# A change to a kernel

A Trainium2 kernel in Tile. Each change is traced through the code before it is run; then its result is given, and at the end why.

## The inputs

From the reference program:

~~~python
D_MODEL = 2048
BATCH = 1
SEQ = 256
DEPTH = 1
DEC_BATCH = 8
DEC_SEQ = 1
PAST_LEN = 2048
PAGE_SIZE = 128
HEAD_DIM = 64
ATT_WIDTH = D_MODEL // 2
N_Q_HEADS = ATT_WIDTH // HEAD_DIM
N_KV_HEADS = 4
GQA_GROUP = N_Q_HEADS // N_KV_HEADS
KV_WIDTH = N_KV_HEADS * HEAD_DIM
RWKV_WIDTH = D_MODEL - ATT_WIDTH
RWKV_HEADS = RWKV_WIDTH // HEAD_DIM
WINDOW = 128
BLOCK = 128
N_BUCKETS = 32
MAX_DISTANCE = 128
DECAY_LORA = 64
AAA_LORA = 64
GATE_LORA = 128
D_FF = 5504
ATT_COLS = ATT_WIDTH + 2 * KV_WIDTH
SHIFT_COLS = 3 * RWKV_WIDTH + DECAY_LORA + AAA_LORA + GATE_LORA
IN_COLS = ATT_COLS + SHIFT_COLS
RMS_EPS = 1e-5
GN_EPS = 64e-5
FFN_RES = 0.5
kernel_name = "hymba_swa_sink_rwkv7_macaron_step"
~~~

The reference program's inputs, by name, type and shape:

~~~text
x_prompt: float32 [1, 256, 2048]
x_sample: float32 [8, 1, 2048]
cache_k: float32 [1, 8, 128, 4, 64]
cache_v: float32 [1, 8, 128, 4, 64]
state_wkv: float32 [1, 8, 16, 64, 64]
state_shift: float32 [1, 8, 3328]
rel_bias: float32 [32, 16]
ffn1_norm: float32 [1, 2048]
ffn1_w_gate: float32 [1, 2048, 5504]
ffn1_w_up: float32 [1, 2048, 5504]
ffn1_w_down: float32 [1, 5504, 2048]
mix_norm: float32 [1, 2048]
w_in: float32 [1, 2048, 4864]
attn_sinks: float32 [1, 16]
shift_mu: float32 [1, 3328]
decay_w0: float32 [1, 1024]
decay_w2: float32 [1, 64, 1024]
aaa_a0: float32 [1, 1024]
aaa_a2: float32 [1, 64, 1024]
gate_g2: float32 [1, 128, 1024]
key_k: float32 [1, 1024]
key_a: float32 [1, 1024]
bonus_r_k: float32 [1, 16, 64]
ln_x_w: float32 [1, 1024]
ln_x_b: float32 [1, 1024]
w_out: float32 [1, 2048, 2048]
ffn2_norm: float32 [1, 2048]
ffn2_w_gate: float32 [1, 2048, 5504]
ffn2_w_up: float32 [1, 2048, 5504]
ffn2_w_down: float32 [1, 5504, 2048]
final_norm: float32 [2048]
~~~

## The kernel

This version passes the check below. Parts that the changes do not touch are left out, as marked.

~~~python
import math
from contextlib import ExitStack, nullcontext
import numpy as np
import concourse.bass as bass
import concourse.tile as tile
from concourse import mybir
F32 = mybir.dt.float32
F32R = mybir.dt.float32r
AF = mybir.ActivationFunctionType
ALU = mybir.AluOpType
AX = mybir.AxisListType
P = 128
NP = 256
NB = 8
T = NP + NB
D = 2048
KD = 16
FF = 5504
NF = 43
NPAIR = 8
NSH = 26
NIN = 38
HALF = (slice(0, 64), slice(64, 128))
PARTS = [8, 7, 7, 7, 7, 7]
BATCH = [2, 2, 2, 2]
CH, NRAW, NHL = 4, 6, 4
NACC, NM = 3, 5
NH, NQ, NT, NLD = 16, 8, 16, 8
ROW = 320
NWARM = 11
NGM, NKR, NUV, NTT, NBT = 10, 5, 3, 2, 5
LAG = (8, 8, 5, 8)
P1 = (1, 3, 1, 1)
P2 = (2, 4, 1, 1)
TURN = 4
HOP = 3
NSTEP = 3
DWAIT = (11, 13, 13, 7)
PW = (2, 1, 3, 3, 9)
PZ = (2, 4, 2, 4)
PX = (1, 2, 1, 1)
DL = 2
XA = 3
ROWS = ((0, 96), (96, 96), (192, 72))
ALPHA = math.exp(-0.5)
LKV = 26
AHEAD = [*range(3, 20), *range(26, 30)]
SEQ = [('b', 0), ('b', 1), ('b', 2), ('kv', 0), ('kv', 1), ('kv', 2), ('kv', 3), ('q', 0), ('q', 1), ('q', 2), ('q', 3), ('b', 3), ('q', 4), ('q', 5), ('q', 6), ('q', 7)]
PASS = [[0, 1, 2, 3], [8, 9, 10, 11, 12, 13, 14, 15], [4, 5, 6, 7]]
VG1, VGM, VG2, VGF = 0, 16, 32, 48
VMU, VKK, VKA, VA0, VW0, VRK, VLW, VLB, VSK, VSD = 64, 90, 98, 106, 114, 122, 130, 138, 146, 162
NVEC = 163
CID, CBO, CCM, CMK = 0, 128, 256, 384
def body(tc, I, O):
    nc = tc.nc
    V, A, G, TE, SP = nc.vector, nc.scalar, nc.gpsimd, nc.tensor, nc.sync
    cnt = [0]
    big = [None]
    def uid(s):
        cnt[0] += 1
        return f"{s}{cnt[0]}"
    def tt(e, out, a, b, op):
        return e.tensor_tensor(out=out, in0=a, in1=b, op=op)
    def stt(out, a, s, b, op0, op1):
        return V.scalar_tensor_tensor(out=out, in0=a, scalar=s, in1=b, op0=op0, op1=op1)
    def ts(e, out, a, s1, op0, s2=None, op1=None):
        k = {} if op1 is None else dict(op1=op1)
        e.tensor_scalar(out=out, in0=a, scalar1=s1, scalar2=s2, op0=op0, **k)
    def act(out, in_, f, **k):
        return A.activation(out=out, in_=in_, func=f, **k)
    def bc(ap, shape):
        return ap.broadcast_to(list(shape))
    def mm(out, lhsT, rhs, start=True, stop=True, **k):
        return TE.matmul(out, lhsT, rhs, start=start, stop=stop, **k)
    def behind(i):
        tc.add_manual_dep(i.ins, big[0].ins.name, mybir.DependencyInfo(mybir.DependencyClass.NoSync, mybir.DependencyReason.SCHED_ONLY))
        return i
    tasks = []
    def tick(hold=()):
        for g in list(tasks):
            if g not in hold and next(g, tasks) is tasks:
                tasks.remove(g)
    def drain(only, hold=()):
        while any(g in only for g in tasks):
            tick(hold)
    def spawn(g):
        tasks.append(g)
        return g
    def pause(n):
        for _ in range(n):
            yield
    with ExitStack() as ctx:
        cp = ctx.enter_context(tc.tile_pool(name="cp", bufs=1))
        sp = ctx.enter_context(tc.tile_pool(name="sp", bufs=1))
        wp = ctx.enter_context(tc.tile_pool(name="wp", bufs=1))
        pp = ctx.enter_context(tc.tile_pool(name="pp", bufs=1, space=bass.MemoryType.PSUM))
        dp = ctx.enter_context(tc.tile_pool(name="dp", bufs=1, space=bass.MemoryType.DRAM))
        cur = [None]
        def blk(tag, n, dt=F32):
            t = sp.tile([P, n * ROW + (16 if tag == "e" else 0)], dt, tag=tag, bufs=1, name=uid(tag))
            return [t[:, j * ROW:j * ROW + T] for j in range(n)]
        def pairs(*rows):
            return [(t[j], t[j - 1]) for t in rows for j in range(len(t) - 1, 0, -2)]
        def tmp(shape=(P, T), dt=F32):
            pool, n = cur[0]
            return pool.tile(list(shape), dt, tag="t", bufs=n, name=uid("t"))
        def acc():
            return pp.tile([P, 512], F32, tag="acc", bufs=NACC, name=uid("acc"))
        def mp():
            return pp.tile([P, 512], F32, tag="m", bufs=NM, name=uid("m"))
        def chunk(src, n, e, ahead=True):
            w = n * P
            with tc.high_priority() if ahead else nullcontext():
                raw = wp.tile([P, CH * P], F32, tag="raw", bufs=NRAW, name=uid("raw"))
                hi = wp.tile([P, CH * P], F32R, tag="hi", bufs=NHL, name=uid("hi"))
                lo = wp.tile([P, CH * P], F32R, tag="lo", bufs=NHL, name=uid("lo"))
                SP.dma_start(raw[:, :w], src)
                A.copy(hi[:, :w], raw[:, :w])
                tt(e, lo[:, :w], raw[:, :w], hi[:, :w].bitcast(F32), ALU.subtract)
            return hi, lo
        def gemm(ps, src, xs, step=None, rng=None, ahead=True, ready=None, kept=None):
            n = len(xs)
            for k0 in range(0, n, CH):
                k1 = min(n, k0 + CH)
                if rng and k0 not in rng:
                    continue
                hi, lo = kept if kept and k1 == n else ready or chunk(src[:, k0 * P:k1 * P], k1 - k0, V, ahead)
                for k in range(k0, k1):
                    xh, xl = xs[k]
# ... lines 130 to 135 left out
        vec = cp.tile([P, NVEC], F32, name="vec")
        C = cp.tile([P, 512], F32, name="C")
        ss = cp.tile([P, NSH, NB], F32, name="ss")
        ones = cp.tile([P, P], F32, name="ones")
        G.memset(ones, 1.0)
        eps = cp.tile([P, 2], F32, name="eps")
# ... lines 142 to 147 left out
        def vc(i):
            return vec[:, i:i + 1]
        class Norm:
            def __init__(self, col, to=None, sq=None, most=2, gains=None):
                self.gains = vec[:, col:col + KD] if gains is None else gains
                self.most, self.xs, self.sums = most, [], [[], []]
                self.to, self.sq, self.free = to, sq, []
            def split(self, x, pin=False):
                k = len(self.xs)
                g = self.gains[:, k:k + 1]
                hi, lo = self.to[k]
                keep = tc.keep_in_program_order if pin else lambda i: i
                ins = keep(act(hi, x, AF.Copy, scale=g))
                keep(stt(lo, x, g, hi.bitcast(F32), ALU.mult, ALU.subtract))
                self.xs.append((hi, lo))
                return ins
            def square(self, x, e=0, pin=False):
                if not (self.sums[0] or self.sums[1] or self.free):
                    self.free = list(self.sq)
                sq = self.free.pop(0)
                keep = tc.keep_in_program_order if pin else lambda i: i
                if e:
                    keep(tt(V, sq, x, x, ALU.mult))
                else:
                    keep(act(sq, x, AF.Square))
                self.sums[e].append(sq)
# ... lines 174 to 178 left out
            def rstd(self, r):
                ps = mp()
                p = self.sums[0] + self.sums[1]
                for i, q in enumerate(p):
                    mm(ps[:, :T], ones, q, i == 0, i == len(p) - 1)
                act(r, ps[:, :T], AF.Sqrt, scale=1.0 / D, bias=eps[:, 0:1])
                V.reciprocal(r, r)
                return r
        def early(pi):
            keep = tc.keep_in_program_order
            if pi == 1:
                keep(A.dma_start(vec, I["vec"]))
                keep(A.dma_start(C, I["cst"]))
                keep(A.dma_start(ss, I["shs"]))
        copies = [(n, c, b) for n, c in (("ks", "ck"), ("vs", "cv")) for b in range(NB)]
        def copy_one():
            n, c, b = copies.pop()
            tc.keep_in_program_order(A.dma_start(O[n][b, 0:127, :], I[c][b, 1:128, :]))
        def hblock(nf):
            h = cur[0][0].tile([P, max(PARTS), 2, ROW], F32R, tag="h", bufs=2, name=uid("h"))
            return [(h[:, k, 1, :T], h[:, k, 0, :T]) for k in reversed(range(nf))]
        def ffn(nrm, xr, gu, dn, nxt, load, begin=None, side=None, ready=None, end=None):
            rstd = None
            f0 = 0
            for pi, nf in enumerate(PARTS):
# ... lines 204 to 208 left out
                if first:
# ... lines 210 to 213 left out
                    for k0 in range(0, KD, CH):
# ... lines 215 to 217 left out
                        for i, ps in enumerate(banks):
                            with tc.issue_after(at.ins) if begin and k0 == 0 < i else nullcontext():
                                gemm(ps, gu[i // 2, i % 2], xs, rng=(k0,), ahead=False, ready=ready)
                            ready = None
                            if i >= len(banks) - CH and k0 + CH < KD:
                                load(k0 + CH + i - len(banks) + CH)
                    for f in range(n0):
                        raw = [tmp(), tmp()]
                        V.tensor_copy(raw[0], banks[2 * f][:, :T])
                        A.copy(raw[1], banks[2 * f + 1][:, :T])
                        late.append((f, *raw))
                for f in range(f0 + n0 if first else f0, f0 + nf):
                    pgu = [acc(), acc()]
                    if first and f == n0:
                        sq = iter(range(KD))
                        def step():
                            for k in [x for _, x in zip(range(2), sq)]:
                                nrm.square(xr[k], k % 2, True)
                    else:
                        step = None
                    if begin and pi and copies:
# ... lines 239 to 247 left out
                    now = [late.pop()]
                    for _ in range(len(late) if last else min(len(late), 2 if first and f == n0 + 1 else 1)):
                        now.append(late.pop(0))
                    for j, pg, pu in now:
                        E = V if last else G
# ... lines 253 to 259 left out
                        hi, lo = hs[j - f0]
                        A.copy(hi, u)
                        tt(E, lo, u, hi.bitcast(F32), ALU.subtract)
                if pi == len(PARTS) - 1:
                    nrm.xs = None
# ... lines 265 to 274 left out
        def split_early(fp):
# ... lines 276 to 278 left out
            while todo or raw or parts:
                if parts:
                    to, both = parts.pop()
                    for d, x in zip(to, both):
                        keep(SP.dma_start(d, x.bitcast(F32) if len(d.shape) == 2 else x.bitcast(F32).rearrange("p (k c) -> p k c", k=2)))
                if raw:
                    to, x = raw.pop()
                    hi, lo = (fp.tile([P, CH * P], F32R, tag=n, bufs=2, name=uid(n)) for n in ("eh", "el"))
                    keep(A.copy(hi, x))
                    keep(tt(V, lo, x, hi.bitcast(F32), ALU.subtract))
                    parts.append((to, (hi, lo)))
                if todo:
                    src, to = todo.pop(0)
                    x = fp.tile([P, CH * P], F32, tag="er", bufs=2, name=uid("er"))
                    keep(SP.dma_start(x, src))
                    raw.append((to, x))
                yield
        def first_ffn(n2):
            def load(k0):
                return n1.split(xr[k0], True)
            def nxt(o):
                n2.split(xr[o])
                n2.square(xr[o])
                A.dma_start(xsp[o], xr[o])
            with tc.tile_pool(name="f1", bufs=1) as fp:
                cur[0] = (fp, NH)
                x0 = fp.tile([P, KD + T], F32, name="x0")
# ... lines 306 to 311 left out
                for e, j0, j1 in ((A, 1, 2), (SP, 2, 4)):
                    xg = fp.tile([P, j1 - j0, T], F32, name=uid("x"))
                    e.dma_start(xg, I["xT"][:, j0:j1, :])
                    xr += [xg[:, j] for j in range(j1 - j0)]
                def more(q):
                    xg = fp.tile([P, 4, T], F32, tag="x", bufs=3, name=uid("x"))
                    tc.keep_in_program_order(A.dma_start(xg, I["xT"][:, q * 4:q * 4 + 4, :]))
                    xr.extend(xg[:, j] for j in range(4))
# ... lines 320 to 322 left out
        def dec_state(fp, XR):
# ... lines 324 to 326 left out
            def bj(i):
                return bc(XR[:, i:i + 1, :], shp)
            for k in range(64 // n):
                r = slice(k * n, k * n + n)
                S, t1, t2 = (fp.tile(list(shp), F32, tag="sd", bufs=9, name=uid("sd")) for _ in range(3))
                SP.dma_start(S, I["st"][:, r, :])
                yield
                keep(tt(V, t1, bc(XR[:, 3, r].unsqueeze(2), shp), bj(4), ALU.mult))
                keep(tt(V, S, S, bj(1), ALU.mult))
                keep(tt(V, t2, bc(XR[:, 0, r].unsqueeze(2), shp), bj(2), ALU.mult))
                keep(tt(V, S, S, t2, ALU.subtract))
                keep(tt(V, S, S, t1, ALU.add))
                yield
                SP.dma_start(O["wkvs"][:, r, :], S)
        def mixing(n2, n3, XD, XR):
            with tc.tile_pool(name="mx", bufs=1) as mx:
                cur[0] = (mx, NT)
                return mixing_body(mx, n2, n3, XD, XR)
        def mixing_body(mx, n2, n3, XD, XR):
            def fix(shape, name):
                return mx.tile(list(shape), F32, name=name)
            def ring(shape, tag, bufs):
                return mx.tile(list(shape), F32, tag=tag, bufs=bufs, name=uid(tag))
            def load(src, shape):
                t = ring(shape, "ld", NLD)
                SP.dma_start(t, src)
                return t
            ident, bo, cm = C[:, CID:CID + P], C[:, CBO:CBO + P], C[:, CCM:CCM + P]
            msk = C[:, CMK:CMK + P]
            keep = fix((P, NP), "keep")
            G.memset(keep, 1.0)
            G.memset(keep.rearrange("p (c t) -> p c t", c=4)[:, :, 0:1], 0.0)
# ... lines 359 to 361 left out
            PJ = [fix((P, 268), f"pj{i}") for i in range(3)]
# ... lines 363 to 377 left out
            scr = [dp.tile([BATCH[b] * 16, 1024], F32, tag=f"sa{b}", name=f"sa{b}") for b in range(nbat)]
# ... lines 379 to 381 left out
            def fetch(i):
                if i >= len(AHEAD):
                    return
                if not early:
                    early[None] = sp.tile([P, 8 * ROW], F32, tag="o", bufs=1, name=uid("o"))
                x = early[None][:, 16 + i % 2 * 8 * P:16 + (i % 2 + 1) * 8 * P]
                with tc.high_priority():
                    SP.dma_start(x.rearrange("p (e c) -> p e c", e=2), kept[i])
                early[AHEAD[i]] = [x[:, e * CH * P:(e + 1) * CH * P].bitcast(F32R) for e in range(2)]
            def win(t):
                ps = acc()
                if t + 1 == AHEAD[0] or t in AHEAD:
                    fetch(AHEAD.index(t) + 1 if t in AHEAD else 0)
                gemm(ps, I["win"][t], n2.xs, tick, kept=early.get(t))
                if not have[0]:
                    n2.rstd(rs)
                    have[0] = True
                return ps
            def shifted(t, d):
                ps = win(t)
                pj = PJ[t % 3]
                with tc.high_priority():
                    tt(V, pj[:, 1:1 + T], ps[:, :T], rs, ALU.mult)
                G.tensor_copy(shc[:, t, :], pj[:, NP:NP + NB + 1])
                act(d[:, :NP], pj[:, 0:NP], AF.Copy, scale=vc(VMU + t))
                A.copy(d[:, NP:], ss[:, t, :])
                stt(d, pj[:, 1:1 + T], nmu[:, t:t + 1], d, ALU.mult, ALU.add)
                return d
            lor = blk("e", 2, F32R)
            gate = [mx.tile([P, T], F32R, name=f"gate{i}") for i in range(2)]
            def parts(src):
                return [load(src[:, e], (P, 256)).bitcast(F32R) for e in range(2)]
            class Batch:
                pass
            def c4(x):
                return x[:, :NP].rearrange("p (c t) -> p c t", c=4)
            def prep(p, bt, k, xrr, xk, xv):
                lw = parts(low[:, p])
# ... lines 420 to 434 left out
                W, Wi = tmp((P, 4, 65)), tmp((P, 4, 64))
                V.tensor_tensor_scan(Wi.rearrange("p c t -> p (c t)"), keep, sg[:, :NP], 0.0, ALU.mult, ALU.add)
                G.memset(W[:, :, 0:1], 1.0)
                act(W[:, :, 1:65], Wi, AF.Exp, scale=-ALPHA)
                act(Wi, Wi, AF.Exp, scale=ALPHA)
                tc.keep_in_program_order(act(XD[:, 1, p, :], sg[:, NP:T], AF.Exp, scale=-ALPHA))
                G.tensor_copy(wc[:, p, :], W[:, :, 64])
                yield from pause(PW[1])
# ... lines 443 to 450 left out
                BK, KR = ring((P, 4, 3, 64), "bk", 2), ring((P, 3, 4, 64), "kr", NKR)
# ... lines 452 to 456 left out
                tt(V, BK[:, :, 1, :], c4(kx), Wi, ALU.mult)
                ts(G, XD[:, 6, p, :], kk[:, NP:T], 0.5, ALU.mult)
                for i, src in ((2, b), (3, xv), (4, kx), (5, xrr)):
                    G.tensor_copy(XD[:, i, p, :], src[:, NP:T])
                dq = rk[:, T:].rearrange("p (s b) -> p s b", s=2)
                tt(G, XD[:, 7, p, :], XD[:, 1, p, :], XD[:, 5, p, :], ALU.mult)
                tt(G, dq, XD[:, 2:5:2, p, :], bc(XD[:, 5:6, p, :], (P, 2, NB)), ALU.mult)
                vp = mp()
                for tb in range(2):
                    TE.transpose(vp[:, tb * P:(tb + 1) * P], xv[:, tb * P:(tb + 1) * P], ident)
                for e in range(2):
                    for h in range(2):
                        A.copy(bt.UV[HALF[1 - h], e:4:2, k, HALF[h]],
                               vp[HALF[e], :256].rearrange("p (c t) -> p c t", c=2)[:, :, HALF[h]])
                yield from pause(PW[2])
# ... lines 472 to 475 left out
                tt(V, bv, bps[:, :T], xv, ALU.mult)
                A.copy(rk[:, T:], bps[:, T:T + 2 * NB])
                bt.near += 1
                yield from pause(PX[0])
                while bt.near < bt.n:
                    yield
                gps = [mp(), mp()]
                for c in range(4):
                    for h in range(2):
                        r = HALF[h]
                        mm(gps[h][:, c * P:(c + 1) * P], BK[r, c, h:h + 2, :], KR[r, 0:2, c, :])
                for h in range(2):
                    gm = ring((P, 4, P), "gm", NGM)
                    bt.Gm[k][h] = gm
                    tt(V, gm, gps[h].rearrange("p (c t) -> p c t", c=4), bc(msk.unsqueeze(1), (P, 4, P)), ALU.mult)
                    for blk in range(2):
                        x = blk * 32
                        SP.dma_start(
                            scr[bt.i].rearrange("(h b k c) (s t) -> h b k s c t", h=2, b=2, c=4, s=32)[h, blk, k],
                            gm[h * 64 + x:h * 64 + x + 32, :, x:x + 32])
                    if h:
                        st = [load(I["sT"][p, :, 4 * i:4 * i + 4], (P, 4, 64)) for i in range(2)]
                    yield
                kp = mp()
                for tb in range(2):
                    TE.transpose(kp[:, tb * P:(tb + 1) * P], KR[:, 0, 2 * tb:2 * tb + 2, :], ident)
                for e in range(2):
                    for h in range(2):
                        A.copy(KR[HALF[h], 0, e:4:2, :],
                               kp[HALF[e], :256].rearrange("p (c t) -> p c t", c=2)[:, :, HALF[h]])
                bp = mp()
                for c in range(4):
                    TE.transpose(bp[:, c * P:(c + 1) * P], BK[:, c, 0:2, :], ident)
                bp = bp.rearrange("p (c t) -> p c t", c=4)
                BT = ring((P, 4, P), "BT", NBT)
                A.copy(BT[:, :, HALF[0]], bp[:, :, HALF[0]])
                for h in range(2):
                    A.copy(BT[HALF[h], :, HALF[1]], bp[HALF[1 - h], :, HALF[1]])
                bt.BT[k] = BT
                yield from pause(PX[1])
                gv, dps = mp(), mp()
                for i in range(NB):
                    c, g = i // 2, i % 2
                    for h in range(2):
                        r, o = HALF[h], HALF[1 - h]
                        mm(dps[r, 2 * i:2 * i + 2], st[i // 4][r, i % 4, :], XD[r, 6:8, p, i])
                        if h == g:
                            mm(gv[r, c * 64:c * 64 + 64], bt.Gm[k][h][o, c, 0:64], bt.UV[o, c, k, r])
                A.copy(KR[:, 2], gv[:, :256].rearrange("p (c t) -> p c t", c=4))
                dv = dps[:, 0:16].rearrange("p (b s) -> p s b", s=2)
                A.copy(XD[:, 0, p, :], dv[:, 0])
                tt(G, dq, dq, XD[:, 0:4:3, p, :], ALU.mult)
                tt(V, dq[:, 0], dv[:, 1], dq[:, 0], ALU.subtract)
                tt(G, XD[:, 7, p, :], dq[:, 0], dq[:, 1], ALU.add)
                yield
                bt.left -= 1
            def newbatch(i):
                bt = Batch()
                n = BATCH[i]
                bt.i, bt.n, bt.left, bt.p0, bt.near = i, n, n, sum(BATCH[:i]), 0
                bt.KR, bt.bv = [None] * n, [None] * n
                bt.Gm = [[None, None] for _ in range(n)]
                bt.BT = [None] * n
                bt.UV = ring((P, 4, n, P), "uv", NUV)
                return bt
            def chain(bt):
                n = bt.n
                while bt.left:
                    yield
                nr = n * 16
                ng = P // nr
                nj = 32 // ng
                X = ring((ng * nr, 32, 32), "X", 1)
                Y = ring((ng * nr, nj, 32), "Xt", 1)
                SP.dma_start(X.rearrange("p s t -> p (s t)"), bc(scr[bt.i].unsqueeze(1), (nr, ng, 1024)))
                for g in range(ng):
                    SP.dma_start(Y.rearrange("(r g) j t -> g r j t", g=ng)[g],
                                 scr[bt.i].rearrange("r (j g t) -> g r j t", g=ng, t=32)[g])
                TT = ring((P, n * 4, 64), "TT", NTT)
                for h in range(2):
                    G.memset(TT[h * 64 + 32:h * 64 + 64, :, 0:32], 0.0)
                yield from pause(DWAIT[bt.i])
                for s in range(1, 31):
                    m, w = -(-s // ng), 31 - s
                    t = ring((ng * nr, m, w), "st", 2)
                    shp = (ng * nr, m, w)
                    keep = behind if s == 1 else lambda i: i
                    keep(tt(V, t, bc(X[:, s:s + 1, s + 1:], shp), bc(Y[:, :m, s:s + 1], shp), ALU.mult))
                    tt(V, Y[:, :m, s + 1:], Y[:, :m, s + 1:], t, ALU.add)
                    if s % NSTEP == 0:
                        yield
                YT = X[:, 0:nj, :]
                V.transpose(YT, Y)
                W, PT = ring((P, n, 3, 64), "W", 1), ring((P, n, 3, 64), "PT", 1)
                TN = PT.rearrange("p k c t -> p (k c t)")[:, :n * 128].rearrange("p (m t) -> p m t", t=32)
                tt(V, TN.rearrange("p m (j g) -> p m j g", g=ng), YT.rearrange("p j (m g) -> p m j g", g=ng),
                   bc(unit.rearrange("p (j g) -> p j g", g=ng).unsqueeze(1), (P, n * 4, nj, ng)), ALU.add)
                V.transpose(TT[:, :, 32:64], TN)
                for h in range(2):
                    x = h * 64
                    V.transpose(TT[x:x + 32, :, 0:32], TN[x:x + 32])
                yield from pause(LAG[bt.i])
                ps = mp()
                for k in range(n):
                    for c in range(4):
                        for h in range(2):
                            j = k * 4 + c
                            mm(ps[h * 64 + 32:h * 64 + 64, j * 32:j * 32 + 32],
                               bt.Gm[k][h][h * 64:h * 64 + 32, c, 32:64], TN[h * 64:h * 64 + 32, j, :])
                zs = W.rearrange("p k c t -> p (k c t)")[:, :n * 128].rearrange("p (m t) -> p m t", t=32)
                for h in range(2):
                    r = slice(h * 64 + 32, h * 64 + 64)
                    A.copy(zs[r], ps[r, :n * P].rearrange("p (c t) -> p c t", t=32))
                yield from pause(PZ[bt.i])
                ps = mp()
                for j in range(4 * n):
                    for h in range(2):
                        r = slice(h * 64 + 32, h * 64 + 64)
                        mm(ps[h * 64:h * 64 + 32, j * 32:j * 32 + 32], zs[r, j, :], TT[r, j, 32:64])
                for h in range(2):
                    r = slice(h * 64, h * 64 + 32)
                    A.copy(TT[r, :, 32:64], ps[r, :n * P].rearrange("p (c t) -> p c t", t=32))
                yield from pause(P1[bt.i])
                uv = bt.UV
                N = ring((P, n, 4, 64), "N", 1)
                ub, wb = mp(), mp()
                for k in range(n):
                    for c in range(4):
                        x = (k * 4 + c) * 64
                        for h in range(2):
                            r, o = HALF[h], HALF[1 - h]
                            mm(ub[o, x:x + 64], TT[r, k * 4 + c, :], bt.KR[k][r, 2, c, :])
                            if c:
                                mm(wb[r, x:x + 64], TT[r, k * 4 + c, :], bt.KR[k][r, 0, c, :])
                v = wb[:, :n * 256].rearrange("p (k c t) -> p k c t", k=n, c=4)
                A.copy(W, v[:, :, 1:4, :])
                v = ub[:, :n * 256].rearrange("p (k c t) -> p c k t", k=n, c=4)
                for h in range(2):
                    (A.copy, V.tensor_copy)[h](uv[HALF[h], :, :, HALF[h]], v[HALF[1 - h]])
                yield from pause(P2[bt.i])
                pb, gb = mp(), mp()
                for k in range(n):
                    for c in range(1, 4):
                        x = (k * 3 + c - 1) * 64
                        for h in range(2):
                            r, o = HALF[h], HALF[1 - h]
                            mm(pb[o, x:x + 64], W[r, k, c - 1, :], bt.BT[k][r, c, r])
                            mm(gb[r, x:x + 64], W[r, k, c - 1, :], bt.Gm[k][h][r, c, 64:128])
                v = pb[:, :n * 192].rearrange("p (k c t) -> p k c t", k=n, c=3)
                for h in range(2):
                    r = HALF[h]
                    tt(V, PT[r], v[HALF[1 - h]], bc(ident[r, r].unsqueeze(1).unsqueeze(1), (64, n, 3, 64)), ALU.add)
                v = gb[:, :n * 192].rearrange("p (k c t) -> p k c t", k=n, c=3)
                for k in range(n):
                    tt(V, bt.KR[k][:, 1, 1:4, :], v[:, k], bt.KR[k][:, 1, 1:4, :], ALU.add)
                pN, pY = mp(), mp()
                for k in range(n):
                    for c in range(4):
# ... lines 634 to 637 left out
                for k in range(n):
                    for c in range(4):
                        x = (k * 4 + c) * 64
                        for h in range(2):
                            mm(pY[HALF[1 - h], x:x + 64], bt.Gm[k][h][:, c, 64:128], uv[:, c, k, HALF[h]],
                               k + c == 0, c == 0, skip_group_check=True)
                tt(V, N, pN[:, :n * 256].rearrange("p (k c t) -> p k c t", k=n, c=4),
                   bc(wc[:, bt.p0:bt.p0 + n, :].unsqueeze(3), (P, n, 4, 64)), ALU.mult)
                yield from pause(PX[3])
                S = N[:, :, 0, :]
                for c in range(1, 4):
# ... lines 649 to 658 left out
                    S = Sn
# ... lines 660 to 667 left out
            def turned():
                yield from pause(TURN)
                ps, xt = mp(), mp()
                for i in range(5):
                    TE.transpose((ps, xt)[i > 3][0:64, i % 4 * P:i % 4 * P + P], XD[:, i, :, :], ident)
                yield
                for h in range(2):
                    A.copy(XR[HALF[h], 0:4], ps[0:64].rearrange("p (c t) -> p c t", c=4)[:, :, HALF[h]])
                    A.copy(XR[HALF[h], 4], xt[0:64, HALF[h]])
                yield
            def gnorm(bt, pY, N, g2s):
                n = bt.n
                n4, nd = 4 * n, n * NB
                y, yc = (x.rearrange("p (s t) -> p s t", t=64) for x in (pY[:, :n * NP], N.rearrange("p k c t -> p (k c t)")))
                yd = XD[:, 7, bt.p0:bt.p0 + n, :].rearrange("p k b -> p (k b)")
                r = ring((P, n4 + nd), "yr", 1)
                m = r[:, :n4]
                V.tensor_reduce(out=m, in_=y, op=ALU.add, axis=AX.X)
                stt(yc, bc(m.unsqueeze(2), (P, n4, 64)), -1.0 / 64, y, ALU.mult, ALU.add)
                dps = mp()
                mm(dps[:, :nd], cm, yd)
                sq = ring((P, n * NP + nd), "ysq", 1)
                act(sq[:, n * NP:], dps[:, :nd], AF.Square)
                act(sq[:, :n * NP], yc.rearrange("p s t -> p (s t)"), AF.Square)
                yield from pause(PW[3])
                mm(dps[:, nd:2 * nd], bo, sq[:, n * NP:])
                act(r[:, n4:], dps[:, nd:2 * nd], AF.Sqrt, scale=1.0 / 64, bias=eps[:, 1:2])
                V.tensor_reduce(out=m, in_=sq[:, :n * NP].rearrange("p (s t) -> p s t", t=64), op=ALU.add, axis=AX.X)
                act(m, m, AF.Sqrt, scale=1.0 / 64, bias=eps[:, 1:2])
                V.reciprocal(r, r)
                tt(V, yc, yc, bc(m.unsqueeze(2), (P, n4, 64)), ALU.mult)
                tt(V, sq[:, :nd], dps[:, :nd], r[:, n4:], ALU.mult)
                yield from pause(HOP)
                tp = mp()
# ... lines 702 to 704 left out
                for k in range(n):
# ... lines 706 to 710 left out
                    mm(gp[:, :T], g2s[1][:, c], gate[0], False, True)
                    o4, b4 = (x[:, :NP].rearrange("p (q e t) -> p q e t", q=2, e=2) for x in (o, bt.bv[k]))
                    t4 = tp[:, k * NP:(k + 1) * NP].rearrange("p (q g t) -> p q g t", q=2, g=2)
                    for e in range(2):
                        for h in range(2):
                            r = HALF[h]
                            stt(o4[r, :, e, :], t4[HALF[e], :, 1 - h, :], vc(VLW + p)[r], b4[r, :, e, :], ALU.mult, ALU.add)
                    stt(o[:, NP:], sq[:, k * NB:(k + 1) * NB], vc(VLW + p), bt.bv[k][:, NP:], ALU.mult, ALU.add)
                    stt(o, o, vc(VLB + p), gp[:, :T], ALU.add, ALU.mult)
                    mixed[p] = o
            kT, Vt = [None] * 2, [None] * 2
            dkv = fix((P, 2, 2, NB), "dkv")
            kvn = [None] * 2
            def kvtask(w, p, xs):
                for h in range(2):
                    r = HALF[h]
                    A.dma_start(O[("kp", "vp")[w]][p, r], xs[h % len(xs)][r, P:NP])
                    G.tensor_copy(dkv[r, w, p, :], xs[h % len(xs)][r, NP:T])
                yield
                x = xs[0]
                tp = mp()
                TE.transpose(tp[0:8, 256:384], dkv[:, w, p, :], ident)
                if w:
                    for tb in range(2):
                        TE.transpose(tp[:, tb * P:(tb + 1) * P], x[:, tb * P:(tb + 1) * P], ident)
                    Vt[p] = kvb[4 + p][:, :256].rearrange("p (c t) -> p c t", c=2)
                    A.copy(Vt[p], tp[:, :256].rearrange("p (c t) -> p c t", c=2))
                if p == 0:
                    kvn[w] = tmp((8, 256))
                A.copy(kvn[w][:, p * P:(p + 1) * P], tp[0:8, 256:384])
                if p:
                    A.dma_start(O[("ks", "vs")[w]][:, 127, :], kvn[w])
            def softmax(s, mxv, sinks, n):
                nm, sm, es = (ring((P, 4), "st" + x, 6) for x in "abc")
                ts(V, nm[:, :n], mxv[:, :n], -1.0, ALU.mult)
                for j in range(n):
# ... lines 747 to 752 left out
                for j in range(n):
                    if j < 2:
                        ts(V, s[j], s[j], sm[:, j:j + 1], ALU.mult)
                    else:
                        act(s[j], s[j], AF.Copy, scale=sm[:, j:j + 1])
            def attend(t, q):
                p = t // 4
                G.tensor_copy(qd[:, p, :, t % 4], q[:, NP:T])
                bs = [load(I["bias"][(2 * p + h) * 4 + t % 4], (P, 256)) for h in range(2)]
                yield
                spp = [mp(), mp()]
                hold = lambda i: i
                for a, b, n in ((0, P, NP), (NP, 0, P)):
                    for h in (1, 0):
                        r = HALF[h]
                        hold(mm(spp[h][:, a:a + n], q[r, b:b + P], kT[p][r, 0:n]))
                        hold = tc.keep_in_program_order
                sc = [(tmp((P, 256)), tmp((P, P))) for h in range(2)]
                mxv = ring((P, 4), "mxv", 6)
                for h, sps in enumerate(spp):
                    s1, s0 = sc[h]
                    head = (2 * p + h) * 4 + t % 4
                    for s, a, b, j in ((s1, sps[:, 0:256], bs[h], 0), (s0, sps[:, 256:384], bs[h][:, P:256], 1)):
                        V.tensor_tensor_reduce(out=s, in0=a, in1=b, op0=ALU.add, op1=ALU.max, scale=1.0,
                                               scalar=vc(VSK + head), accum_out=mxv[:, 2 * h + j:2 * h + j + 1])
                softmax([x for y in sc for x in y], mxv, [vc(VSK + (2 * p + h) * 4 + t % 4) for h in range(2)], 4)
                yield
                yield from pause(PW[4])
                for s1, s0 in sc:
                    tp = mp()
                    TE.transpose(tp[:, 0:P], s0, ident)
                    TE.transpose(tp[:, P:2 * P], s1[:, 0:P], ident)
                    TE.transpose(tp[:, 2 * P:3 * P], s1[:, P:256], ident)
                    A.copy(s1, tp[:, 0:256])
                    V.tensor_copy(s0, tp[:, 256:384])
                yield
                pt = sc
                op = mp()
                hold = lambda i: i
                for i, a in ((0, 0), (1, P)):
                    for h in (1, 0):
                        r = HALF[h]
                        hold(mm(op[r, a:NP], Vt[p][:, i, r], pt[h][i], i == 0, i == 1))
                        hold = tc.keep_in_program_order
                A.copy(q[:, :NP], op[:, :NP])
                mixed[8 + t] = q
            sd = fix((P, P), "sd")
            odv = [None]
            qbs = [fix((P, NB, 2, 4), f"qb{p}") for p in range(2)]
            def dec_scores(p):
                yield
                qb = qbs[p]
                G.memset(qb, 0.0)
                for h in range(2):
                    r = HALF[h]
                    G.tensor_copy(qb[r, :, h, :], qd[r, p])
                for b in range(0, NB, 4):
                    kcs = [load(I["kc"][p, b // 2 + i], (P, 2, P)) for i in range(2)]
                    yield from pause(DL)
                    if b == 0:
                        sps = mp()
                        sv = sps[:, :64].rearrange("p (h x) -> p h x", h=2)
                    for j in range(4):
                        x = (b + j) * 4
                        for r in HALF:
                            mm(sv[r, :, x:x + 4], kcs[j // 2][:, j % 2, r], qb[:, b + j])
                A.copy(sd.rearrange("p (h x) -> p h x", h=2)[:, :, p * 32:p * 32 + 32], sv)
            def dec_attend(att, scores):
                while any(g in tasks for g in scores):
                    yield
                st = sd
                pr = qbs[0].rearrange("p b h i -> p (b h i)").rearrange("p (a b i) -> p a b i", a=2, i=4)
                for p in range(2):
                    tt(G, pr[:, p], qd[:, p], bc(dkv[:, 0, p, :].unsqueeze(2), (P, NB, 4)), ALU.mult)
                yield
                s2 = mp()
                TE.transpose(s2[:, 0:P], st, ident)
                for h in range(2):
                    r = HALF[h]
# ... lines 832 to 842 left out
                TE.transpose(tp[:, 0:P], s[:, 0:P], ident)
                pt = sd
                A.copy(pt, tp[:, 0:P])
                pn = mp()
                mm(pn[:, 0:P], ones, dg)
# ... lines 848 to 855 left out
                op = mp()
                ov, pv = (x[:, :P].rearrange("p (h x) -> p h x", h=2) for x in (op, pt))
                cvs = [load(I["cv"][b], (P, 256)) for b in range(2)]
                yield
# ... lines 860 to 876 left out
            for r, x in zip(HALF, lor):
                A.copy(x[0:64], la[r])
                tt(V, x[64:128], la[r], x[0:64].bitcast(F32), ALU.subtract)
            sgl = shifted(1, tmp())
            act(sgl, sgl, AF.Tanh, scale=0.5)
            ts(G, sgl, sgl, 0.5, ALU.mult, 0.5, ALU.add)
            A.copy(gate[0], sgl)
            tt(V, gate[1], sgl, gate[0].bitcast(F32), ALU.subtract)
            bat, att, bts, scores = [], [], [], []
            ob = None
            for kind, i in SEQ:
# ... lines 888 to 897 left out
                elif kind == "kv":
                    w, p = i // 2, i % 2
                    ps = win(LKV + i)
                    if w:
                        xs = (tmp(),)
                        with tc.high_priority():
                            tt(V, xs[0], ps[:, :T], rs, ALU.mult)
                    else:
                        xs = (kvb[p],)
                        kT[p] = xs[0]
                        with tc.high_priority():
                            tt(V, xs[0], ps[:, :T], rs, ALU.mult)
                    spawn(kvtask(w, p, xs))
                else:
                    ps = win(LKV + 4 + i)
                    ob = ob or blk("o", 8)
# ... lines 914 to 923 left out
            for o in range(XA):
                SP.dma_start(xr[o], xsp[o])
            def split(i, to):
                hi, lo = to
                n = T if i < 8 else NP
                A.copy(hi[:, :n], mixed[i][:, :n])
                tt((G, V)[i % 2], lo[:, :n], mixed[i][:, :n], hi[:, :n].bitcast(F32), ALU.subtract)
                mixed[i] = (hi, lo)
            def need(ks):
                return [g for i, g in enumerate(bat) if any(k // 2 == i for k in ks)] + (att[:8] if max(ks) > 7 else [])
            k0 = 0
            late = []
            more = blk("e", 2, F32R)
            n3.to = pairs(blk("y", 8, F32R))
            for pi, ks in enumerate(PASS):
                drain(need(ks))
                if ks[0] > 7:
                    late.append(blk("kv", 6, F32R))
                to = pairs(*(late + [xs4[1], more] if ks[0] > 7 else xs4[:1]))
                with tc.high_priority():
                    for k, t in zip(ks, to):
                        split(k, t)
                if ks[0] > 7:
                    drain(att)
                    with tc.high_priority():
                        for k in ks:
                            hi, lo = mixed[k]
                            src = odv[0][:, (k - 8) // 4, :, k % 4]
                            A.copy(hi[:, NP:], src)
                            tt((G, V)[k % 2], lo[:, NP:], src, hi[:, NP:].bitcast(F32), ALU.subtract)
                for o in range(KD):
                    if not pi and o + XA < KD:
# ... lines 956 to 965 left out
            drain(list(tasks))
            n3.to += pairs(blk("o", 8, F32R), *late, xs4[1], more)
            return xr
        def second_ffn(n3, xr, XR):
            fin = Norm(VGF, most=3)
            def load(k):
                if k >= CH:
                    n3.split(xr[k], True)
            with tc.tile_pool(name="f2", bufs=1) as fp:
                cur[0] = (fp, NH)
                ys = [fp.tile([P, 4, T], F32, tag="y", bufs=4, name=uid("y")) for _ in range(4)]
                rt = fp.tile([P, 48], F32, name="rt")
                sq = fp.tile([P, NQ, T], F32, name="sq")
                n3.sq = fin.sq = [sq[:, j] for j in range(NQ)]
                def nxt(o):
                    fin.square(xr[o])
                    if o == 0:
                        act(rt[:, 7:8], fin.sums[0][0][:, 0:1], AF.Sqrt)
                    act(ys[o // 4][:, o % 4], xr[o], AF.Copy, scale=vc(VGF + o))
                def last(ps, x):
                    a, b = slice(0, 176), slice(176, T)
                    q = fin.free.pop(0)
                    u, w = fin.sums[0]
                    tt(G, w, w, u, ALU.add)
                    stt(x[:, a], ps[:, a], 0.5, x[:, a], ALU.mult, ALU.add)
                    stt(x[:, b], ps[:, b], 0.5, x[:, b], ALU.mult, ALU.add)
                    tt(V, q[:, b], x[:, b], x[:, b], ALU.mult)
                    act(q[:, a], x[:, a], AF.Square)
                    fin.sums[0] = [w, q]
                    act(ys[3][:, 3], x, AF.Copy, scale=vc(VGF + KD - 1))
# ... lines 996 to 1003 left out
                def sums(i):
                    for j, (c, n) in enumerate(ROWS):
                        keep(mm(sm[0:n, j:j + 1], p[i][:, c:c + n], ones[:, 0:1], i + j == 0, i == 1, skip_group_check=True))
                def turns(k):
                    for _ in range(k):
                        j, o = todo.pop(0)
                        c, n = ROWS[j]
                        keep(TE.transpose(turn[j][0:n, o * P:o * P + P], ys[2][:, o, c:c + n], ident))
                def spread(to):
                    for j, (c, n) in enumerate(ROWS):
                        keep(TE.transpose(to[:, c:c + n], bc(rt[0:n, j:j + 1], (n, P)), ident[0:n, 0:n]))
                sums(0)
                turns(5)
# ... lines 1017 to 1020 left out
                yt = fp.tile([P, 3, 512], F32, name="yt")
# ... lines 1022 to 1032 left out
                SP.dma_start(o, y)
                A.copy(rb, again[:, :T])
                r, x, y, o = ends[2]
                act(y, x, AF.Copy, scale=r)
# ... lines 1037 to 1042 left out
        low = dp.tile([P, NPAIR + len(BATCH), 2, 256], F32, tag="low", name="low")
        kept = dp.tile([len(AHEAD), P, 2, CH * P], F32, tag="kept", name="kept")
        xsp = [dp.tile([P, T], F32, tag=f"xsp{o}", name=f"xsp{o}") for o in range(KD)]
# ... lines 1046 to 1049 left out
        with tc.tile_pool(name="dx", bufs=1) as dx:
            XD = dx.tile([P, 8, NPAIR, NB], F32, name="XD")
            XR = dx.tile([P, 5, 64], F32, name="XR")
            second_ffn(n3, mixing(n2, n3, XD, XR), XR)
OUTS = dict(yT=(P, 12, T), yt=(T, 512), kp=(2, P, P), vp=(2, P, P), ks=(NB, P, 256), vs=(NB, P, 256),
            wkvp=(NPAIR, P, 64), wkvs=(P, 64, 64), sh=(P, NSH, NB + 1))
def _sources():
    att, o = 1536, []
    t = lambda s: np.arange(s, s + P)
    o += [t(att + 3072), t(att + 3200)]
    for p in range(8):
        o += [t(att + j * 1024 + p * P) for j in range(3)]
    o += [t(1024), t(1152), t(1280), t(1408)]
    for q in range(8):
        o.append(_qcols(q))
    return np.concatenate(o)
def _qcols(t):
    p, i = t // 4, t % 4
    return np.concatenate([np.arange(h * 64, h * 64 + 64) for h in (8 * p + i, 8 * p + 4 + i)])
def _buckets():
    n = np.arange(0, 129)
    large = 16 + (np.log(np.maximum(n, 1) / 16.0) / math.log(8.0) * 16).astype(np.int64)
    return np.where(n < 16, n, np.minimum(large, 31))
def layout(i):
# ... lines 1074 to 1082 left out
    a["win"] = c(i["w_in"][0][:, cols].reshape(KD, P, NIN, P).transpose(2, 1, 0, 3).reshape(NIN, P, D))
    rows = np.concatenate([1024 + k * P + np.arange(P) if k < 8 else _qcols(k - 8) for ks in PASS for k in ks])
    a["wout"] = c(i["w_out"][0][rows].reshape(KD, P, KD, P).transpose(2, 1, 0, 3).reshape(KD, P, D))
    v = lambda x: x.reshape(-1, P).T
# ... lines 1087 to 1114 left out
def unlay(o):
    y = o["yT"].transpose(2, 1, 0).reshape(T, 12 * P)
    y = np.concatenate([y[:, :8 * P], o["yt"], y[:, 8 * P:]], 1)
    kv = lambda x: np.ascontiguousarray(x.reshape(2, 2, 64, P).transpose(3, 0, 1, 2)).reshape(1, 1, P, 4, 64)
    wp = o["wkvp"].reshape(16, 64, 64).transpose(0, 2, 1)[None, None]
    ws = o["wkvs"].reshape(2, 8, NB, 64, 64).transpose(2, 1, 0, 3, 4).reshape(1, NB, 16, 64, 64)
    sh = np.empty((9, NSH * P), np.float32)
    sh[:, _sources()[:NSH * P] - 1536] = o["sh"].transpose(2, 1, 0).reshape(9, NSH * P)
    c = np.ascontiguousarray
    return (c(y[None, :NP]), c(y[NP:, None]), kv(o["kp"]), kv(o["vp"]), c(wp), c(sh[None, None, 0]),
            c(o["ks"].reshape(1, NB, P, 4, 64)), c(o["vs"].reshape(1, NB, P, 4, 64)), c(ws), c(sh[None, 1:]))
def kernel(**inputs):
    import concourse.bacc as bacc
    from concourse.bass_utils import run_bass_kernel_spmd
    arrays = layout({k: np.asarray(v) for k, v in inputs.items()})
    nc = bacc.Bacc("TRN2", target_bir_lowering=False, num_devices=1, dynamic_dma_scratch_size=1024)
    I = {k: nc.dram_tensor("in_" + k, v.shape, mybir.dt.from_np(v.dtype), kind="ExternalInput").ap()
         for k, v in arrays.items()}
    O = {k: nc.dram_tensor("out_" + k, s, F32, kind="ExternalOutput").ap() for k, s in OUTS.items()}
    with tile.TileContext(nc, schedule_with_timeline_sim=True) as tc:
        body(tc, I, O)
    r = run_bass_kernel_spmd(nc, [{"in_" + k: v for k, v in arrays.items()}], core_ids=[0])
    return unlay({k: np.asarray(r.results[0]["out_" + k]) for k in OUTS})
~~~

## The check

Each version is built for the chip and then run in the instruction-level simulator with its race detector on. The run must end, and the outputs must be finite and agree with the reference within bounds. A version can fail by a data race, a semaphore race, a deadlock, NaN or inf, wrong values, a read of memory that it has not written, or a refusal by the build. The simulator fills memory that was never written with NaN and refuses most reads of bytes that still belong to an earlier tile. Tile gives a tile its slot at its first write; tiles of one tag take their slots in the order in which the code first writes them, while other ready work may be reordered; a deadlock over slots is found when the kernel is built.

## Change 1, to the kernel above

~~~diff
--- before.py
+++ after.py
@@ -11,6 +11,7 @@
 AX = mybir.AxisListType
 P = 128
 NP = 256
+STRAIGHT = 6
 NB = 8
 T = NP + NB
 D = 2048
@@ -514,18 +515,26 @@
                 bt.BT[k] = BT
                 yield from pause(PX[1])
                 gv, dps = mp(), mp()
-                for i in range(NB):
-                    c, g = i // 2, i % 2
+                def token(i, to):
                     for h in range(2):
-                        r, o = HALF[h], HALF[1 - h]
-                        mm(dps[r, 2 * i:2 * i + 2], st[i // 4][r, i % 4, :], XD[r, 6:8, p, i])
-                        if h == g:
-                            mm(gv[r, c * 64:c * 64 + 64], bt.Gm[k][h][o, c, 0:64], bt.UV[o, c, k, r])
+                        r = HALF[h]
+                        mm(dps[HALF[to[h]], 2 * i:2 * i + 2], st[i // 4][r, i % 4, :], XD[r, 6:8, p, i])
+                for i in range(STRAIGHT):
+                    token(i, (0, 1))
+                    if i < 4:
+                        for h in (1, 0):
+                            r, o = HALF[h], HALF[1 - h]
+                            mm(gv[r, i * 64:i * 64 + 64], bt.Gm[k][h][o, i, 0:64], bt.UV[o, i, k, r])
+                    else:
+                        token(i + NB - STRAIGHT - 4, (1, 0))
                 A.copy(KR[:, 2], gv[:, :256].rearrange("p (c t) -> p c t", c=4))
                 dv = dps[:, 0:16].rearrange("p (b s) -> p s b", s=2)
-                A.copy(XD[:, 0, p, :], dv[:, 0])
+                n = STRAIGHT
+                A.copy(XD[:, 0:8:7, p, 0:n], dv[:, :, 0:n])
+                for h in range(2):
+                    A.copy(XD[HALF[h], 0:8:7, p, n:NB], dv[HALF[1 - h], :, n:NB])
                 tt(G, dq, dq, XD[:, 0:4:3, p, :], ALU.mult)
-                tt(V, dq[:, 0], dv[:, 1], dq[:, 0], ALU.subtract)
+                tt(G, dq[:, 0], XD[:, 7, p, :], dq[:, 0], ALU.subtract)
                 tt(G, XD[:, 7, p, :], dq[:, 0], dq[:, 1], ALU.add)
                 yield
                 bt.left -= 1
@@ -580,21 +589,27 @@
                     for c in range(4):
                         for h in range(2):
                             j = k * 4 + c
-                            mm(ps[h * 64 + 32:h * 64 + 64, j * 32:j * 32 + 32],
+                            x = h * 64 + (32, 0)[c % 2]
+                            mm(ps[x:x + 32, j * 32:j * 32 + 32],
                                bt.Gm[k][h][h * 64:h * 64 + 32, c, 32:64], TN[h * 64:h * 64 + 32, j, :])
                 zs = W.rearrange("p k c t -> p (k c t)")[:, :n * 128].rearrange("p (m t) -> p m t", t=32)
                 for h in range(2):
                     r = slice(h * 64 + 32, h * 64 + 64)
-                    A.copy(zs[r], ps[r, :n * P].rearrange("p (c t) -> p c t", t=32))
+                    for e in range(2):
+                        x = h * 64 + (32, 0)[e]
+                        A.copy(zs[r, e::2], ps[x:x + 32, :n * P].rearrange("p (c t) -> p c t", t=32)[:, e::2])
                 yield from pause(PZ[bt.i])
                 ps = mp()
                 for j in range(4 * n):
                     for h in range(2):
                         r = slice(h * 64 + 32, h * 64 + 64)
-                        mm(ps[h * 64:h * 64 + 32, j * 32:j * 32 + 32], zs[r, j, :], TT[r, j, 32:64])
+                        x = h * 64 + j % 2 * 32
+                        mm(ps[x:x + 32, j * 32:j * 32 + 32], zs[r, j, :], TT[r, j, 32:64])
                 for h in range(2):
                     r = slice(h * 64, h * 64 + 32)
-                    A.copy(TT[r, :, 32:64], ps[r, :n * P].rearrange("p (c t) -> p c t", t=32))
+                    for e in range(2):
+                        x = h * 64 + e * 32
+                        A.copy(TT[r, e::2, 32:64], ps[x:x + 32, :n * P].rearrange("p (c t) -> p c t", t=32)[:, e::2])
                 yield from pause(P1[bt.i])
                 uv = bt.UV
                 N = ring((P, n, 4, 64), "N", 1)
@@ -789,10 +804,10 @@
                 pt = sc
                 op = mp()
                 hold = lambda i: i
-                for i, a in ((0, 0), (1, P)):
+                for i, a, x, e in ((1, P, pt, 1), (0, P, pt, 0), (0, 0, pt, 2)):
                     for h in (1, 0):
                         r = HALF[h]
-                        hold(mm(op[r, a:NP], Vt[p][:, i, r], pt[h][i], i == 0, i == 1))
+                        hold(mm(op[r, a:a + P], Vt[p][:, i, r], x[h][i][:, (a if e == 0 else 0):][:, :P], e > 0, e != 1))
                         hold = tc.keep_in_program_order
                 A.copy(q[:, :NP], op[:, :NP])
                 mixed[8 + t] = q
~~~

### Trace

1. The diff, hunk by hunk.
   - A new constant `STRAIGHT = 6`.
   - `prep`: the eight-trip loop becomes `token(i, to)` plus a six-trip loop. It touches PSUM tiles `gv` and `dps` (tag "m", 5 bufs), `st`, `XD` rows 0, 6 and 7, `bt.Gm` and `bt.UV`. The copies out of `dps` now also go to `XD[:, 7]`, and one subtract moves from V to G.
   - `chain`: odd blocks of two 32x32 products go to another PSUM quadrant, and the copies to `zs` and `TT` split by parity `e`.
   - `attend`: two products per head become three on `op`, with new start and stop flags.

2. `prep`, names and scope. `NB` is 8. In the printed part of `prep`, `n` is used nowhere before `n = STRAIGHT`; `newbatch` and `chain` have their own `n`. Some lines of `prep` are left out. `token` reads `st`, `dps` and `p` when called, and all three are bound by then.

3. `gv` in the new loop. Trips i = 0 to 3 run `mm(gv[r, i * 64:i * 64 + 64], bt.Gm[k][h][o, i, 0:64], bt.UV[o, i, k, r])` for h = 1 and 0. The old loop had c = i // 2 and one h per trip, so it also gave each of the four c both halves. Columns 0 to 255 on all 128 partitions are written, and `A.copy(KR[:, 2], gv[:, :256]...)` finds them complete.

4. `dps` in the new loop, by hand. `token(i, ...)` writes `dps[..., 2 * i:2 * i + 2]`.
   - i = 0: `token(0, (0, 1))`, columns 0:2, both halves.
   - i = 3: `token(3, (0, 1))`, columns 6:8.
   - i = 4: `token(4, (0, 1))`, columns 8:10, then `token(i + NB - STRAIGHT - 4, (1, 0))`. The index is 4 + 8 - 6 - 4 = 2, so columns 4:6 are written again with halves exchanged.
   - i = 5: `token(5, (0, 1))`, columns 10:12, then index 5 + 8 - 6 - 4 = 3, columns 6:8 again, exchanged.
   - `range(STRAIGHT)` ends there.
   Columns written are 0:12. Tokens 6 and 7, columns 12:16, are written by no call.

5. Does anything read columns 12:16? `dv = dps[:, 0:16].rearrange("p (b s) -> p s b", s=2)` puts token b at columns 2b and 2b + 1. With n = 6, `A.copy(XD[HALF[h], 0:8:7, p, n:NB], dv[HALF[1 - h], :, n:NB])` reads b = 6 and 7, which is columns 12:16, on both halves. Could another instruction fill them? `dps` is named by `token` and these copies only; `gv` is a different tile of tag "m", hence another bank. `first_mm` clears bits, not data, as the Trainium skill's PSUM page says, so matmuls on columns 0:12 leave 12:16 as they were. The read therefore meets bytes that this tile never wrote. With five slots cycling since the norms and the projections, the bank holds an earlier tile's data, for instance a transpose or a `gps` product that covered those columns. The simulator refuses such a read; a fresh bank would hold NaN. This is a failure on every schedule, at the first `prep` to get here.

6. What else follows in the same place? Tokens 2 and 3 hold values of head half h on partitions of half 1 - h, while `A.copy(XD[:, 0:8:7, p, 0:n], dv[:, :, 0:n])` takes them straight. Their decode outputs would be wrong too. That comes later than the refused read, or at best beside it.

7. Could the crossed tokens collide in PSUM before that read? In trip 4, `token(4)` with h = 1 uses rows 64-127 and writes `dps[64:128]`. Next, `token(2, (1, 0))` with h = 0 uses rows 0-63 and writes the same quadrants of the same bank. The Trainium skill's PSUM page says that two TensorE writes from different row tiles into one bank x quadrant must not overlap, with silently wrong sums at 1 or 2 columns, and queue order does not keep row tiles apart. On silicon this is a second hazard. Whether the simulator's detector reports TensorE against itself is not settled by the printed code, so it stays open and is ranked as possible.

8. The rest of the `prep` hunk. `0:8:7` picks XD rows 0 and 7, and the shapes are (128, 2, 6) and (64, 2, 2) on both sides. Overwriting `XD[:, 7]` comes after the matmuls that read `XD[r, 6:8, p, i]`; Tile tracks that write-after-read across engines. The G subtract takes `XD[:, 7]` and `dq`, both in SBUF, so it has no PSUM operand, and the copy that fills XD row 7 is its producer.

9. `chain`, first product. n = 2 gives j = 0 to 7, and j % 2 equals c % 2 because j = 4k + c. Even j lands at partitions h*64+32, odd j at h*64. The copies read `x = h * 64 + (32, 0)[e]` with `[:, e::2]`, four blocks of 32 each, into `zs[r, e::2]`. For h = 1, j = 7, the write at partitions 64:96, columns 224:256 is the last block of e = 1. Each read block has been written. The row tile of a quadrant is h*64 in every case, so two row tiles do not share a quadrant.

10. `chain`, second product. Out quadrant is h*64 + j % 2 * 32 and the copies use h*64 + e*32 with the same parity. Row tile is h*64+32 throughout. The copies write `TT[h*64:h*64+32, e::2, 32:64]`, while the matmuls read rows h*64+32 on; the bytes are disjoint. A later `x = (k * 4 + c) * 64` rebinds `x` before use. Every block is a single start-and-stop product, so a cleared bit loses nothing.

11. `attend`. First (1, P, pt, 1): columns 128:256 from `Vt[p][:, 1, r]` and s0 whole, start True, stop False. Then (0, P, pt, 0): the same columns, `pt[h][0][:, 128:256]`, start False, so it adds. Last (0, 0, pt, 2): columns 0:128 from s1's first half, start True. The clear by the last comes after the accumulation in issue order, which PE keeps for matmuls, and clears bits only. All operands use K = 128, so one row tile. For h = 0 and 1 the quadrants are separate. The sum equals the old one.

12. Weighing. Certain on every schedule: the ScalarE copy of `dps` columns 12:16, which no matmul wrote. Possible earlier: the row-tile overlap on `dps`. Also certain but later: exchanged halves for tokens 2 and 3. The `chain` and `attend` hunks close. The forecast is that the run stops on a read of PSUM bytes that the `dps` tile never wrote and that still belong to an earlier tile of tag "m".

Verdict before the run: it reads memory that it has not written, or goes out of bounds (chance of passing: 2 in 100).

### Result

The version failed with a data race.

~~~text
PsumBankConflict: PSUM bank conflict (core 0): PE WRITE(m2221_11715) and the earlier PE WRITE(m2221_11715) both use PSUM bank 4, partitions 64-95, and nothing orders them: the earlier instruction is PE instruction #6808 and engine PE is only synchronized with PE instructions through #6756. PSUM collision: two Tensor Engine matmuls from different row tiles (stationary operands at SBUF partitions 64 and 0, tiling mode 64x64) write the same PSUM bank quadrant (partitions 64-127 and 64-127) without ordering. The PE array runs different row tiles of one tiling mode concurrently; on trn2 this is NRT error 1004 (PSUM_COLLISION) at 4 or more fp32 columns per matmul and silently wrong sums at 1-2 columns.
Prior Instruction I-11733 :  PE Matmult out=[dt.float32@m2221_11715_set+32776:[[512, 64], [1, 2]]] in=[dt.float32@XD_10611_set+33156:[[512, 64], [64, 2]], dt.float32@ld2202_11616_set+16384:[[256, 64], [1, 64]]] start_tensor_calc=True stop_tensor_calc=True tile_size=(64, 64) tile_position=(64, 64) 
Current Instruction I-11734 :  PE Matmult out=[dt.float32@m2221_11715_set+32772:[[512, 64], [1, 2]]] in=[dt.float32@XD_10611_set+386:[[512, 64], [64, 2]], dt.float32@ld2201_11614_set+128:[[256, 64], [1, 64]]] start_tensor_calc=True stop_tensor_calc=True tile_size=(64, 64) tile_position=(0, 64) 
~~~

## Trying a fix

Step 7 names this fault: offsets +32776 and +32772 are columns 8:10 and 4:6 of `dps`, written by `token(4)` from row tile 64 and crossed `token(2)` from row tile 0. Crossed tokens need `gv`'s bank, already crossed; step 4's index must become 6 and 7.

~~~diff
--- before.py
+++ after.py
@@ -519,5 +519,5 @@
                     for h in range(2):
                         r = HALF[h]
-                        mm(dps[HALF[to[h]], 2 * i:2 * i + 2], st[i // 4][r, i % 4, :], XD[r, 6:8, p, i])
+                        mm((dps, gv)[to[0]][HALF[to[h]], 256 + 2 * i:258 + 2 * i], st[i // 4][r, i % 4, :], XD[r, 6:8, p, i])
                 for i in range(STRAIGHT):
                     token(i, (0, 1))
@@ -527,11 +527,11 @@
                             mm(gv[r, i * 64:i * 64 + 64], bt.Gm[k][h][o, i, 0:64], bt.UV[o, i, k, r])
                     else:
-                        token(i + NB - STRAIGHT - 4, (1, 0))
+                        token(i + NB - STRAIGHT, (1, 0))
                 A.copy(KR[:, 2], gv[:, :256].rearrange("p (c t) -> p c t", c=4))
-                dv = dps[:, 0:16].rearrange("p (b s) -> p s b", s=2)
+                dv, gd = (x[:, 256:272].rearrange("p (b s) -> p s b", s=2) for x in (dps, gv))
                 n = STRAIGHT
                 A.copy(XD[:, 0:8:7, p, 0:n], dv[:, :, 0:n])
                 for h in range(2):
-                    A.copy(XD[HALF[h], 0:8:7, p, n:NB], dv[HALF[1 - h], :, n:NB])
+                    A.copy(XD[HALF[h], 0:8:7, p, n:NB], gd[HALF[1 - h], :, n:NB])
                 tt(G, dq, dq, XD[:, 0:4:3, p, :], ALU.mult)
                 tt(G, dq[:, 0], XD[:, 7, p, :], dq[:, 0], ALU.subtract)
~~~

`dps` now receives only straight products and `gv` only crossed ones, so each bank half has one row tile. Tokens 0 to 5 fill columns 256:268 of `dps`; 6 and 7 fill 268:272 of `gv`, clear of its products in 0:256. Every copied column is written, with no extra PSUM tile. The remaining risk is a hidden fault in the `chain` or `attend` hunks, whose row tiles and flags appear sound. Chance of passing: 86 in 100.

The patched version passed the check.

The run bears out the shared-bank cause; it does not test the index change, `chain` or `attend` hunks separately, and the patched version was not run on a chip. The patch cures both slips: crossed tokens write `gv`, and indices 6 and 7 replace 2 and 3. No part of the change is given up and no wait is added. A third PSUM tile for the crossed tokens would also separate the row tiles, at the price of another slot of tag "m".

## Why change 1 failed

The deciding rule is in the message and in the Trainium skill's PSUM page: different row tiles of one tiling mode may not write one bank and quadrant at once. Disjoint columns do not help. Before the change, `dps` took only straight halves and `gv` only crossed ones, which kept one row tile per quadrant.

On silicon this is a real fault: the skill page gives silently wrong sums at 1-2 columns, and these outputs have two.

The trace in hindsight. Step 7 found the exact pair but ranked it only possible, holding that whether the detector reports `TensorE against itself is not settled`. The check runs the race detector and fails a version by a data race, and the PSUM page states the row-tile rule for two TensorE writes of one tiling mode, as these are.

Step 5 took the read of `dv[HALF[1 - h], :, n:NB]` as the failure "on every schedule", and step 12 put it first. That ScalarE copy comes after the matmuls of all six trips, while the colliding pair issues in trip 4, so step 12's ranking was backwards.

The index fault in steps 4-6 is real in the code: in the failing version tokens 6 and 7 are never computed, and columns 12:16 stay unwritten. How the checker would report it alone was not run. In the patched version both tokens are computed, and `gd` reads exactly their columns. The exchanged halves of tokens 2 and 3 are gone too.

To carry over. When a change moves a matmul's output to another half, list for each PSUM bank and quadrant the stationary operand's start partition of every matmul into it; two row tiles of one tiling mode there with no wait or explicit drain between is a conflict even at disjoint columns, and comes before any fault in a later read of that tile.
